# A change to a kernel

A Trainium2 kernel in Tile. Each change is traced through the code before it is run; then its result is given, and at the end why.

## The inputs

From the reference program:

~~~python
D_MODEL = 1024
BATCH = 1
SEQ = 512
DEPTH = 1
HEAD_DIM = 64
RET_HEADS = 8
NSA_HEADS = 8
NSA_KV_HEADS = 2
NSA_GROUP = NSA_HEADS // NSA_KV_HEADS
D_RET = RET_HEADS * HEAD_DIM
D_NSA = NSA_HEADS * HEAD_DIM
D_MIX = D_RET + D_NSA
D_KV = NSA_KV_HEADS * HEAD_DIM
N_BRANCH = 3
RET_CHUNK = 128
ROPE_THETA = 10000.0
CMP_BLOCK = 32
CMP_STRIDE = 16
CMP_HIDDEN = 256
SLC_BLOCK = 64
SLC_TOPK = 16
SLC_QBLOCK = 64
WIN_SIZE = 512
WIN_QBLOCK = 128
EPS = 1e-6
NEG = -1e30
FORCE_BONUS = 1e4
IN_WIDTHS = (D_RET, D_RET, D_RET, D_RET,
             D_NSA, D_NSA,
             D_KV, D_KV, D_KV, D_KV, D_KV, D_KV,
             N_BRANCH * NSA_HEADS)
D_IN = sum(IN_WIDTHS)
SPLIT_POINTS = [int(s) for s in np.cumsum(IN_WIDTHS)[:-1]]
kernel_name = "hymba_retnet_nsa_layer"
_first_inputs = setup_inputs
_narrow_inputs = setup_inputs
~~~

The reference program's inputs, by name, type and shape:

~~~text
x: float32 [1, 512, 1024]
norm_w: float32 [1, 1024]
w_in: float32 [1, 1024, 3864]
ret_norm_w: float32 [1, 8, 64]
q_norm_w: float32 [1, 64]
k_norm_cmp: float32 [1, 64]
k_norm_slc: float32 [1, 64]
k_norm_win: float32 [1, 64]
cmp_pos_k: float32 [1, 32, 64]
cmp_w1_k: float32 [1, 2048, 256]
cmp_w2_k: float32 [1, 256, 64]
cmp_pos_v: float32 [1, 32, 64]
cmp_w1_v: float32 [1, 2048, 256]
cmp_w2_v: float32 [1, 256, 64]
b_gate: float32 [1, 24]
w_out: float32 [1, 1024, 1024]
~~~

## The kernel

This version passes the check below.

~~~python
from contextlib import ExitStack
import numpy as np
import concourse.bass as bass
import concourse.tile as tile
from concourse import mybir
from concourse._compat import with_exitstack
F32 = mybir.dt.float32
F32R = mybir.dt.float32r
AF = mybir.ActivationFunctionType
ALU = mybir.AluOpType
AX = mybir.AxisListType
P = 128
T = 512
NT = 4
DM = 1024
KT = 8
HD = 64
EPS = 1e-6
NEG = -1e30
NCMP = 31
RQ, RK, RV, RG, NQ, NG, CK, SK, WK, GL = 0, 512, 1024, 1536, 2048, 2560, 3072, 3328, 3584, 3840
FILL_A = 1250.0
FILL_R0 = 2000.0
FILL_R1 = 2000.0
C_NEG = 0
C_CAU = C_NEG + 128
C_CMK = C_CAU + 128
C_ROWV = C_CMK + 128
C_BLK = C_ROWV + 4
C_FOLD = C_BLK + 4
C_COS = C_FOLD + 64
C_SIN = C_COS + 128
C_GQ = C_SIN + 256
C_GK = C_GQ + 32
C_END = C_GK + 32
R_QW, R_KC, R_KS, R_KW, R_BG = 0, 64, 128, 192, 256
R_END = 280
def shape_constants():
    c = np.zeros((P, C_END), np.float32)
    p = np.arange(P)
    c[:, C_NEG:C_NEG + 128] = np.where(p[None, :] <= p[:, None], 0.0, NEG)
    c[:, C_CAU:C_CAU + 128] = (p[None, :] >= p[:, None])
    n = np.arange(32)
    for i in range(NT):
        t = i * P + p
        ok = (16 * n[None, :] + 31 <= t[:, None]) & (n[None, :] < NCMP)
        c[:, C_CMK + 32 * i:C_CMK + 32 * i + 32] = np.where(ok, 0.0, NEG)
        c[:, C_ROWV + i] = t >= 31
    c[:, C_BLK:C_BLK + 4] = (p[:, None] // 32 == np.arange(4)[None, :])
    c[:, C_FOLD:C_FOLD + 64] = (p[:, None] % 64 == np.arange(64)[None, :])
    half = HD // 2
    ex = (np.arange(half, dtype=np.float32) / np.float32(half)).astype(np.float64)
    inv = (10000.0 ** (-ex)).astype(np.float32)
    t = np.arange(T, dtype=np.float32)
    ang = (t[:, None] * inv[None, :]).astype(np.float32).astype(np.float64)
    cos, sin = np.cos(ang), np.sin(ang)
    sin2 = np.concatenate([-sin, sin], 1)
    lg = np.log1p(-np.exp2(-5.0 - np.arange(8))).astype(np.float32).astype(np.float64)
    gq = np.exp(lg[None, :] * (np.arange(T) + 1.0)[:, None])
    gk = np.exp(-lg[None, :] * (np.arange(T) + 1.0)[:, None]) * HD ** -0.5
    for off, a in ((C_COS, cos), (C_SIN, sin2), (C_GQ, gq), (C_GK, gk)):
        w = a.shape[1]
        c[:, off:off + NT * w] = a.reshape(NT, P, w).transpose(1, 0, 2).reshape(P, NT * w)
    return c
@with_exitstack
def layer_kernel(ctx: ExitStack, tc: tile.TileContext, x, norm_w, w_in, w_out, ret_w, rowp, colp,
                 w1k, w2k, w1v, w2v, idc, cst, out):
    nc = tc.nc
    sb = ctx.enter_context(tc.tile_pool(name="sb", bufs=1))
    ps = ctx.enter_context(tc.tile_pool(name="ps", bufs=1, space=bass.MemoryType.PSUM))
    cnt = [0]
    SBB = {"B": 8, "P": 2, "raw": 2, "wh": 4, "wl": 4, "hlh": 3, "qn": 2, "sq": 3, "oS": 3, "kn": 2,
           "PTh": 2, "PTl": 2, "ss": 4, "rs": 4, "ss8": 3, "rs8": 3, "sm4": 3, "r4": 3, "mx4": 4}
    PSB = {"acc": 3, "S": 2, "T": 2, "O": 1}
    use = {}
    def S(shape, tag, dt=F32):
        use[tag] = max(use.get(tag, 0), int(np.prod(shape[1:])) * 4 * SBB.get(tag, 1))
        cnt[0] += 1
        return sb.tile(shape, dt, tag=tag, name=f"{tag}_{cnt[0]}", bufs=SBB.get(tag, 1))
    def PS(tag):
        cnt[0] += 1
        return ps.tile([P, 512], F32, tag="ps" + tag, name=f"ps{tag}_{cnt[0]}", bufs=PSB[tag])
    def mm(o, lhsT, rhs, start, stop):
        nc.tensor.matmul(o, lhsT, rhs, start=start, stop=stop)
    def f(ap):
        return ap.bitcast(F32)
    def bc(ap, d):
        return ap[:, :, None].to_broadcast([P, ap.shape[1], d])
    V, A, G = nc.vector, nc.scalar, nc.gpsimd
    units = []
    def add_units(src, c0, us, how):
        v = src.rearrange("(k p) c -> p k c", p=P)
        for a, u in enumerate(us):
            units.append((v[:, 4 * u:4 * u + 4, c0:c0 + 256], how[2 * a:2 * a + 2]))
    STREAM = [(w_in, CK, "PPVV"), (w_in, SK, "VPVP"), (w1k, 0, "VPVPVPVP"), (w_in, NQ, "VPVP"),
              (w1v, 0, "VPVPVPVP"), (w_in, WK, "VPVP"),
              (w_in, NG, "PPPP"), (w_in, NQ + 256, "PPVP"), (w_in, NG + 256, "PPPP"), (w_in, RK, "PVPV"),
              (w_in, RQ, "VVPV"), (w_in, RV, "PVPP"), (w_in, RG, "PPPP"), (w_in, RG + 256, "PPPP"),
              (w_in, RV + 256, "PPPP"), (w_in, RK + 256, "PVPV"), (w_in, RQ + 256, "VVPV")]
    for src, c0, how in STREAM:
        add_units(src, c0, range(len(how) // 2), how)
    for u in range(2):
        for c0 in range(0, DM, 256):
            add_units(w_out, c0, [u], "PV")
    raws = []
    ready = []
    pos = [0, 0]
    def load_unit():
        if pos[0] < len(units):
            raw = S([P, 4, 256], "raw")
            ap, how = units[pos[0]]
            nc.sync.dma_start(raw, ap)
            pos[0] += 1
            raws.append((raw, how))
    def prep_unit():
        if not raws:
            load_unit()
        raw, how = raws.pop(0)
        for a in range(2):
            wh = S([P, 2, 256], "wh", F32R)
            wl = S([P, 2, 256], "wl", F32R)
            r = raw[:, 2 * a:2 * a + 2]
            A.copy(wh, r)
            eng = V if how[a] == "V" else G
            eng.tensor_tensor(wl, r, f(wh), op=ALU.subtract)
            ready.append((wh, wl))
    def next_unit():
        while len(ready) < 3 and (raws or pos[0] < len(units)):
            prep_unit()
        return ready.pop(0)
    xr = x.rearrange("(t p) c -> t p c", p=P)
    xs = [S([P, 1024], "B") for _ in range(NT)]
    identt = S([P, P], "ident")
    nwr = S([1, 1024], "P")
    nc.sync.dma_start(xs[0], xr[0])
    nc.scalar.dma_start(identt, idc)
    nc.scalar.dma_start(nwr, norm_w)
    nc.sync.dma_start(xs[1], xr[1])
    load_unit()
    nc.sync.dma_start(xs[2], xr[2])
    nc.sync.dma_start(xs[3], xr[3])
    load_unit()
    cs = S([P, C_END], "cst")
    nc.sync.dma_start(cs, cst)
    ident = identt[:, :]
    fold = cs[:, C_FOLD:C_FOLD + 64]
    mhalf = S([P, 8], "mhalf")
    G.memset(mhalf, -0.5)
    ones = S([1, P], "ones")
    G.memset(ones, 1.0)
    nwp = [PS("S"), PS("S")]
    for b in range(2):
        mm(nwp[b], ones, nwr[:, 512 * b:512 * b + 512], True, True)
    hTh = S([P, KT, T], "hTh", F32R)
    hTl = S([P, KT, T], "hTl", F32R)
    identr = S([P, P], "identr", F32R)
    for i in range(NT):
        xt = xs[i]
        xn = S([P, 1024], "B")
        ss = S([P, 1], "ss")
        A.activation(xn, xt, AF.Square, accum_out=ss)
        rs = S([P, 1], "rs")
        V.tensor_scalar(ss, ss, 1.0 / DM, EPS, op0=ALU.mult, op1=ALU.add)
        G.tensor_tensor(rs, ss, mhalf[:, 0:1], op=ALU.pow)
        for b in range(2):
            V.scalar_tensor_tensor(xn[:, 512 * b:512 * b + 512], xt[:, 512 * b:512 * b + 512], rs, nwp[b],
                                   op0=ALU.mult, op1=ALU.mult)
        for b in range(2):
            tp = PS("T")
            for k in range(4):
                nc.tensor.transpose(tp[:, k * 128:k * 128 + 128], xn[:, (4 * b + k) * 128:(4 * b + k + 1) * 128], ident)
            tv = tp.rearrange("p (k t) -> p k t", k=4)
            dh = hTh[:, 4 * b:4 * b + 4, i * P:i * P + P]
            A.copy(dh, tv)
            V.tensor_tensor(hTl[:, 4 * b:4 * b + 4, i * P:i * P + P], tv, f(dh), op=ALU.subtract)
    V.tensor_copy(identr, ident)
    rowb = S([P, R_END], "rowb")
    nc.sync.dma_start(rowb, rowp[0:1, :].to_broadcast([P, R_END]))
    colb = S([P, 32], "colb")
    nc.sync.dma_start(colb, colp)
    w2t = S([P, 2, 2, 64], "w2t")
    nc.sync.dma_start(w2t[:, 0], w2k.rearrange("(k p) d -> p k d", p=P))
    nc.sync.dma_start(w2t[:, 1], w2v.rearrange("(k p) d -> p k d", p=P))
    kwq = S([P, 3, 64], "kwq")
    V.scalar_tensor_tensor(
        kwq, rowb[:, R_KC:R_KC + 192].rearrange("p (b d) -> p b d", b=3), 8.0,
        rowb[:, None, R_QW:R_QW + 64].to_broadcast([P, 3, 64]), op0=ALU.mult, op1=ALU.mult)
    def hh_(k):
        return hTh[:, k, :]
    def hl_(k):
        return hTl[:, k, :]
    def part(bank, b, ts, u, wh, wl, lh, ll, first, last):
        for kk in range(2):
            k = 2 * u + kk
            for t in ts:
                o = bank[:, t * 256:t * 256 + 256]
                lt = slice((2 * b + t) * P, (2 * b + t + 1) * P)
                mm(o, lh(k)[:, lt], wh[:, kk], first and kk == 0 and t == ts[0], False)
                mm(o, lh(k)[:, lt], wl[:, kk], False, False)
                mm(o, ll(k)[:, lt], wh[:, kk], False, last and kk == 1 and t == ts[-1])
    def proj(evac, lh=hh_, ll=hl_, us=(0, 1, 2, 3)):
        banks = [None, None]
        for u in us:
            w = next_unit()
            for b in range(2):
                if u == us[0]:
                    banks[b] = PS("acc")
                part(banks[b], b, (0, 1), u, *w, lh, ll, u == us[0], u == us[-1])
                if u == us[-1]:
                    evac(b, banks[b])
                yield 1280
    def proj_tile_major(evac):
        us = [next_unit() for _ in range(4)]
        for b in range(2):
            bank = PS("acc")
            for t in range(2):
                for u in range(4):
                    part(bank, b, (t,), u, *us[u], hh_, hl_, t == 0 and u == 0, t == 1 and u == 3)
            evac(b, bank)
            yield 5120
    def drain(g):
        for _ in g:
            pass
    fillers = []
    credit = [0.0]
    def fill(ns):
        credit[0] += ns
        while credit[0] > 0 and fillers:
            try:
                credit[0] -= next(fillers[0])
            except StopIteration:
                fillers.pop(0)
    def rms_scale(src, n):
        sq = S([P, 512], "sq")
        w = n * 64
        sv = sq[:, :w]
        if len(src.shape) == 4:
            sv = sv.rearrange("p (a n d) -> p a n d", a=src.shape[1], d=64)
        else:
            sv = sv.rearrange("p (n d) -> p n d", d=64)
        A.activation(sv, src, AF.Square)
        ss = S([P, 8], "ss8")
        V.reduce_sum(ss[:, :n], sq[:, :w].rearrange("p (n d) -> p n d", d=64), axis=AX.X)
        V.tensor_scalar(ss[:, :n], ss[:, :n], HD * EPS, None, op0=ALU.add)
        rs = S([P, 8], "rs8")
        G.tensor_tensor(rs[:, :n], ss[:, :n], mhalf[:, :n], op=ALU.pow)
        return rs[:, :n]
    def split_transpose_k(src, evac):
        n = src.shape[1]
        hlh = S([P, 4, 3, 64], "hlh", F32R)
        A.copy(hlh[:, :n, 0:3:2, :], src[:, :, None, :].to_broadcast([P, n, 2, 64]))
        G.tensor_tensor(hlh[:, :n, 1], src, f(hlh[:, :n, 0]), op=ALU.subtract)
        return hlh
    ckv = S([P, NT, 256], "yr")
    def ck_evac(b, bank):
        A.copy(ckv[:, 2 * b:2 * b + 2], bank.rearrange("p (t c) -> p t c", t=2))
    drain(proj_tile_major(ck_evac))
    kTg = [S([P, 2, 2, T], "B", F32R) for _ in range(2)]
    qTg = [S([P, 4, T], "B", F32R) for _ in range(2)]
    VHL = S([P, NT, 2, 2, 2, 64], "B", F32R)
    def kv_evac(br):
        def go(b, bank):
            v = bank.rearrange("p (t s g d) -> p t s g d", t=2, s=2, g=2)
            rs = rms_scale(v[:, :, 0], 4)
            kn = S([P, 4, 64], "kn")
            rsb = rs.rearrange("p (t g) -> p t g", t=2)[:, :, :, None].to_broadcast([P, 2, 2, 64])
            V.tensor_tensor(kn.rearrange("p (t g) d -> p t g d", t=2), v[:, :, 0], rsb, op=ALU.mult)
            dh = VHL[:, 2 * b:2 * b + 2, br, :, 0, :]
            A.copy(dh, v[:, :, 1])
            V.tensor_tensor(VHL[:, 2 * b:2 * b + 2, br, :, 1, :], v[:, :, 1], f(dh), op=ALU.subtract)
            G.tensor_tensor(kn, kn, kwq[:, None, 1 + br].to_broadcast([P, 4, 64]), op=ALU.mult)
            hlh = split_transpose_k(kn, None)
            for g in range(2):
                tp = PS("T")
                for t in range(2):
                    for s in range(2):
                        c = s * 256 + t * 128
                        nc.tensor.transpose(tp.bitcast(F32R)[:, c:c + 128], hlh[:, 2 * t + g, s:s + 2, :], identr)
                V.tensor_copy(kTg[g][:, br, :, 256 * b:256 * b + 256], tp.rearrange("p (s c) -> p s c", s=2))
        return go
    def q_split_transpose(src, dst, b):
        for t in range(2):
            hlh = S([P, 4, 3, 64], "hlh", F32R)
            s4 = src[:, 4 * t:4 * t + 4]
            A.copy(hlh[:, :, 0], s4)
            G.tensor_tensor(hlh[:, :, 1], s4, f(hlh[:, :, 0]), op=ALU.subtract)
            tp = PS("T")
            for h in range(4):
                nc.tensor.transpose(tp.bitcast(F32R)[:, h * 128:h * 128 + 128], hlh[:, h, 0:2, :], identr)
            A.copy(dst[:, :, (2 * b + t) * P:(2 * b + t + 1) * P], tp.rearrange("p (h c) -> p h c", h=4))
    def q_evac(g):
        def go(b, bank):
            v = bank.rearrange("p (n d) -> p n d", d=64)
            rs = rms_scale(v, 8)
            qn = S([P, 8, 64], "qn")
            V.tensor_tensor(qn, v, bc(rs, 64), op=ALU.mult)
            q_split_transpose(qn, qTg[g], b)
        return go
    kcT = S([P, 2, 64], "kcT", F32R)
    VCh = S([P, 2, 4, 64], "VCh", F32R)
    VCl = S([P, 2, 4, 64], "VCl", F32R)
    xbs = [None, None]
    def compress_in(kv):
        tp = PS("T")
        for t in range(NT):
            nc.tensor.transpose(tp[:, t * 128:t * 128 + 128], ckv[:, t, kv * 128:kv * 128 + 128], ident)
        kv2 = S([P, 2, 256], "sq")
        tv = tp.rearrange("p (m r) -> p r m", r=2)
        for g in range(2):
            for r in range(2):
                dst, src = kv2[r * 64:r * 64 + 64, g, :], tv[g * 64:g * 64 + 64, r, :]
                if r == 0:
                    A.copy(dst, src)
                else:
                    V.tensor_copy(dst, src)
        xbf = S([P, 16, 2, 32], "P")
        G.memset(xbf[:, :, :, 31:32], 0.0)
        for a in range(2):
            src = kv2.rearrange("p g (m b) -> p b g m", b=8)[:, :, :, a:a + 31]
            pe = colb[:, 16 * kv + 8 * a:16 * kv + 8 * a + 8][:, :, None, None].to_broadcast([P, 8, 2, 31])
            V.tensor_tensor(xbf[:, 8 * a:8 * a + 8, :, 0:31], src, pe, op=ALU.add)
        xb = S([P, 16, 2, 64], "B", F32R)
        xv = xbf.rearrange("p j g n -> p j (g n)")
        A.copy(xb[:, :, 0], xv)
        G.tensor_tensor(xb[:, :, 1], xv, f(xb[:, :, 0]), op=ALU.subtract)
        xbs[kv] = xb
    def compress(kv):
        xb = xbs[kv]
        hp = PS("acc")
        for u in range(8):
            wh, wl = next_unit()
            for kk in range(2):
                j = 2 * u + kk
                mm(hp[:, :256], xb[:, j], wh[:, kk], j == 0, False)
                mm(hp[:, :256], xb[:, j], wl[:, kk], False, j == 15)
        h1 = S([64, 3, 256], "hlh")
        A.copy(h1[:, 0], hp[64:128, :256])
        V.tensor_tensor(h1[:, 1], hp[0:64, :256], h1[:, 0], op=ALU.add)
        A.activation(h1[:, 0], h1[:, 1], AF.Tanh, scale=0.5)
        V.scalar_tensor_tensor(h1[:, 2], h1[:, 0], 1.0, h1[:, 1], op0=ALU.add, op1=ALU.mult)
        tp2 = PS("T")
        for k in range(2):
            nc.tensor.transpose(tp2[:, k * 64:k * 64 + 64], h1[:, 2, k * 128:k * 128 + 128], ident[:64, :64])
        if kv == 0:
            h1T = S([P, 2, 64], "h1T")
            A.activation(h1T, tp2[:, :128].rearrange("p (k n) -> p k n", k=2), AF.Copy, scale=0.5)
            kp = PS("T")
            for k in range(2):
                mm(kp[:64, :64], h1T[:, k], w2t[:, 0, k], k == 0, k == 1)
            sqc = S([64, 64], "sqc")
            ssc = S([64, 1], "ssc")
            A.activation(sqc, kp[:64, :64], AF.Square, accum_out=ssc)
            V.tensor_scalar(ssc, ssc, HD * EPS, None, op0=ALU.add)
            rsc = S([64, 1], "rsc")
            G.tensor_tensor(rsc, ssc, mhalf[:64, 0:1], op=ALU.pow)
            kcn = S([64, 64], "kcn")
            V.scalar_tensor_tensor(kcn, kp[:64, :64], rsc, kwq[:64, 0], op0=ALU.mult, op1=ALU.mult)
            kch = S([64, 3, 64], "kch", F32R)
            V.tensor_copy(kch[:, 0], kcn)
            V.tensor_copy(kch[:, 2], kcn)
            V.tensor_tensor(kch[:, 1], kcn, f(kch[:, 0]), op=ALU.subtract)
            tp3 = PS("T")
            for s in range(2):
                nc.tensor.transpose(tp3.bitcast(F32R)[:, s * 64:s * 64 + 64], kch[:, s:s + 2, :], identr[:64, :64])
            A.copy(kcT, tp3[:, :128].rearrange("p (s n) -> p s n", s=2))
        else:
            h1R = S([P, 4, 4, 32], "qn")
            A.activation(h1R, tp2[:, :128].rearrange("p (a n) -> p a n", a=4)[:, :, None, :]
                         .to_broadcast([P, 4, 4, 32]), AF.Copy, scale=0.5)
            vp = PS("T")
            for g in range(2):
                for k in range(2):
                    mm(vp[:, g * 64:g * 64 + 64], h1R[:, 2 * k + g], w2t[:, 1, k], k == 0, k == 1)
            vcf = S([P, 2, 4, 64], "qn")
            for g in range(2):
                V.tensor_tensor(
                    vcf[:, g], vp[:, None, g * 64:g * 64 + 64].to_broadcast([P, 4, 64]),
                    cs[:, C_BLK:C_BLK + 4, None].to_broadcast([P, 4, 64]), op=ALU.mult)
            A.copy(VCh, vcf)
            G.tensor_tensor(VCl, vcf, f(VCh), op=ALU.subtract)
    compress_in(0)
    compress_in(1)
    drain(proj(kv_evac(0)))
    compress(0)
    drain(proj(q_evac(0)))
    compress(1)
    drain(proj(kv_evac(1)))
    glr = S([P, KT, 24], "qn")
    nc.sync.dma_start(glr, w_in.rearrange("(k p) c -> p k c", p=P)[:, :, GL:GL + 24])
    glw = S([P, KT, 128], "B", F32R)
    G.memset(f(glw), 0.0)
    A.copy(glw[:, :, 0:24], glr)
    G.tensor_tensor(glw[:, :, 64:88], glr, f(glw[:, :, 0:24]), op=ALU.subtract)
    gps = PS("acc")
    for k in range(KT):
        mm(gps, glw[:, k], hTh[:, k], k == 0, False)
        mm(gps, glw[:, k], hTl[:, k], False, k == KT - 1)
    gsb = S([P, 512], "oS")
    A.copy(gsb, gps)
    gtp = PS("T")
    for t in range(NT):
        nc.tensor.transpose(gtp[:, t * 128:t * 128 + 128], gsb[:, t * 128:t * 128 + 128], ident)
    gv = gtp.rearrange("p (t c) -> p t c", t=NT)
    gate = S([P, NT, 24], "gate")
    V.tensor_tensor(gate, gv[:, :, 0:24], rowb[:, None, R_BG:R_BG + 24].to_broadcast([P, NT, 24]), op=ALU.add)
    V.tensor_tensor(gate, gv[:, :, 64:88], gate, op=ALU.add)
    A.activation(gate, gate, AF.Tanh, scale=0.5)
    V.tensor_scalar(gate, gate, 0.5, 0.5, op0=ALU.mult, op1=ALU.add)
    V.tensor_tensor(gate[:, :, 0:8], gate[:, :, 0:8],
                    cs[:, C_ROWV:C_ROWV + 4, None].to_broadcast([P, 4, 8]), op=ALU.mult)
    PcT = [None, None]
    def cmp_attention(g):
        sc = PS("S")
        for i in range(NT):
            for h in range(4):
                c = i * 128 + h * 32
                for s in range(2):
                    mm(sc[:, c:c + 32], qTg[g][:, h, i * P:i * P + P], kcT[:, s, g * 32:g * 32 + 32], s == 0, s == 1)
        yield 900
        pc = S([P, NT, 4, 32], "qn")
        pcf = pc.rearrange("p i h n -> p (i h) n")
        V.tensor_tensor(pc, sc.rearrange("p (i h n) -> p i h n", i=NT, h=4),
                        cs[:, C_CMK:C_CMK + 128].rearrange("p (i n) -> p i n", i=NT)[:, :, None, :]
                        .to_broadcast([P, NT, 4, 32]), op=ALU.add)
        mx = S([P, 16], "mxc")
        V.tensor_reduce(mx, pcf, axis=AX.X, op=ALU.max)
        G.tensor_tensor(pcf, pcf, bc(mx, 32), op=ALU.subtract)
        A.activation(pc, pc, AF.Exp)
        sm = S([P, 16], "smc")
        V.reduce_sum(sm, pcf, axis=AX.X)
        V.reciprocal(sm, sm)
        V.tensor_tensor(sm.rearrange("p (i h) -> p i h", i=NT), sm.rearrange("p (i h) -> p i h", i=NT),
                        gate[:, :, 4 * g:4 * g + 4], op=ALU.mult)
        G.tensor_tensor(pcf, pcf, bc(sm, 32), op=ALU.mult)
        tp = PS("T")
        for i in range(NT):
            nc.tensor.transpose(tp[:, i * P:i * P + P], pc[:, i], ident)
        pt = S([P, 2, 512], "PcT", F32R)
        A.copy(pt[:, 0], tp)
        V.tensor_tensor(pt[:, 1], tp, f(pt[:, 0]), op=ALU.subtract)
        PcT[g] = pt
        yield 430
    def silu2(bank, dst):
        th = S([P, 512], "sq")
        A.activation(th, bank, AF.Tanh, scale=0.5)
        V.scalar_tensor_tensor(dst, th.rearrange("p (t c) -> p t c", t=2), 1.0,
                               bank.rearrange("p (t c) -> p t c", t=2), op0=ALU.add, op1=ALU.mult)
    yn = S([P, NT, 512], "yn")
    def ng_evac(hf):
        def go(b, bank):
            silu2(bank, yn[:, 2 * b:2 * b + 2, 256 * hf:256 * hf + 256])
        return go
    rkT, rqT, rV = {}, {}, {}
    yr = []
    def rope(bank, b, hf, goff):
        v = bank.rearrange("p (t h d) -> p t h d", t=2, h=4)
        xg = S([P, 2, 4, 64], "qn")
        gt = cs[:, goff:goff + 32].rearrange("p (t h) -> p t h", t=4)[:, 2 * b:2 * b + 2, 4 * hf:4 * hf + 4]
        V.tensor_tensor(xg, v, gt[:, :, :, None].to_broadcast([P, 2, 4, 64]), op=ALU.mult)
        co = cs[:, C_COS:C_COS + 128].rearrange("p (t d) -> p t d", t=4)[:, 2 * b:2 * b + 2]
        si = cs[:, C_SIN:C_SIN + 256].rearrange("p (t d) -> p t d", t=4)[:, 2 * b:2 * b + 2]
        t1 = S([P, 2, 4, 64], "sq")
        t2 = S([P, 2, 4, 64], "sq")
        for t in range(2):
            G.tensor_tensor(t1[:, t].rearrange("p h (r d) -> p (h r) d", r=2),
                            xg[:, t].rearrange("p h (r d) -> p (h r) d", r=2),
                            co[:, t, None, :].to_broadcast([P, 8, 32]), op=ALU.mult)
        G.tensor_tensor(t2[:, :, :, 0:32], xg[:, :, :, 32:64],
                        si[:, :, None, 0:32].to_broadcast([P, 2, 4, 32]), op=ALU.mult)
        G.tensor_tensor(t2[:, :, :, 32:64], xg[:, :, :, 0:32],
                        si[:, :, None, 32:64].to_broadcast([P, 2, 4, 32]), op=ALU.mult)
        G.tensor_tensor(xg, t1, t2, op=ALU.add)
        return xg.rearrange("p t h d -> p (t h) d")
    def rk_evac(hf):
        def go(b, bank):
            if b == 0:
                rkT[hf] = [S([P, 2, 2, T], "B", F32R) for _ in range(2)]
            kr = rope(bank, b, hf, C_GK)
            hl = [split_transpose_k(kr[:, 4 * t:4 * t + 4], None) for t in range(2)]
            for h in range(4):
                tp = PS("T")
                for t in range(2):
                    for s in range(2):
                        c = s * 256 + t * 128
                        nc.tensor.transpose(tp.bitcast(F32R)[:, c:c + 128], hl[t][:, h, s:s + 2, :], identr)
                dst = rkT[hf][h // 2][:, h % 2, :, 256 * b:256 * b + 256]
                if h % 2:
                    A.copy(dst, tp.rearrange("p (s c) -> p s c", s=2))
                else:
                    V.tensor_copy(dst, tp.rearrange("p (s c) -> p s c", s=2))
        return go
    def rq_evac(hf):
        def go(b, bank):
            if b == 0:
                rqT[hf] = S([P, 4, T], "B", F32R)
            q_split_transpose(rope(bank, b, hf, C_GQ), rqT[hf], b)
        return go
    def rv_evac(hf):
        def go(b, bank):
            if b == 0:
                rV[hf] = S([P, NT, 4, 2, 64], "B", F32R)
            v = bank.rearrange("p (t h d) -> p t h d", t=2, h=4)
            for t in range(2):
                dh = rV[hf][:, 2 * b + t, :, 0, :]
                A.copy(dh, v[:, t])
                V.tensor_tensor(rV[hf][:, 2 * b + t, :, 1, :], v[:, t], f(dh), op=ALU.subtract)
        return go
    rwt = {}
    def rg_evac(hf):
        def go(b, bank):
            if not yr:
                yr.append(S([P, NT, 512], "yr"))
            if b == 0:
                rwt[hf] = S([P, 256], "rw")
                nc.sync.dma_start(rwt[hf], ret_w[0:1, 256 * hf:256 * hf + 256].to_broadcast([P, 256]))
            dst = yr[0][:, 2 * b:2 * b + 2, 256 * hf:256 * hf + 256]
            silu2(bank, dst)
            G.tensor_tensor(dst, dst, rwt[hf][:, None, :].to_broadcast([P, 2, 256]), op=ALU.mult)
        return go
    state = {}
    def stage_a(g, i, br):
        qs = slice(i * P, i * P + P)
        w = (i + 1) * P
        nh = 4 if i == 0 else 2 if i == 1 else 1
        pt = S([P, 4, w], "P")
        sm = S([P, 4], "sm4")
        state[g, i, br] = (pt, sm)
        for h0 in range(0, 4, nh):
            sp = PS("S")
            for a in range(nh):
                for s in range(2):
                    mm(sp[:, a * w:a * w + w], qTg[g][:, h0 + a, qs], kTg[g][:, br, s, :w], s == 0, s == 1)
            sv = sp[:, :nh * w].rearrange("p (a w) -> p a w", a=nh)
            dg = sv[:, :, w - P:w]
            V.tensor_tensor(dg, dg, cs[:, None, C_NEG:C_NEG + P].to_broadcast([P, nh, P]), op=ALU.add)
            mx = S([P, 4], "mx4")
            V.tensor_reduce(mx[:, :nh], sv, axis=AX.X, op=ALU.max, negate=True)
            for a in range(nh):
                A.activation(pt[:, h0 + a], sv[:, a], AF.Exp, bias=mx[:, a:a + 1], accum_out=sm[:, h0 + a:h0 + a + 1])
            yield 1.0 * nh * w / 512
    def stage_b(g, i, br):
        pt, sm = state.pop((g, i, br))
        r = S([P, 4], "r4")
        V.reciprocal(r, sm)
        V.tensor_tensor(r, r, gate[:, i, 8 + 8 * br + 4 * g:12 + 8 * br + 4 * g], op=ALU.mult)
        for h in range(4):
            V.tensor_scalar(pt[:, h], pt[:, h], r[:, h:h + 1], None, op0=ALU.mult)
        if br == 0:
            state["po"] = PS("O")
        po = state["po"]
        for j in range(i + 1):
            tp = PS("T")
            for h in range(4):
                nc.tensor.transpose(tp[:, h * 128:h * 128 + 128], pt[:, h, j * P:j * P + P], ident)
            ph = S([P, 512], "PTh", F32R)
            pl = S([P, 512], "PTl", F32R)
            A.copy(ph, tp)
            V.tensor_tensor(pl, tp, f(ph), op=ALU.subtract)
            lv = VHL[:, j, br, g]
            mm(po, lv, ph, br == 0 and j == 0, False)
            mm(po, lv, pl, False, br == 1 and j == i)
            yield 1.0
        if br == 1:
            oS = S([P, 512], "oS")
            A.copy(oS, po)
            pend.append((g, i, oS))
    pend = []
    def fin_tile():
        g, i, oS = pend.pop(0)
        fin = PS("T")
        vch, vcl = VCh[:, g], VCl[:, g]
        pch, pcl = PcT[g][:, 0, i * P:i * P + P], PcT[g][:, 1, i * P:i * P + P]
        mm(fin[:, :256], pch, vch, True, False)
        mm(fin[:, :256], pch, vcl, False, False)
        mm(fin[:, :256], pcl, vch, False, False)
        for h in range(4):
            mm(fin[:, h * 64:h * 64 + 64], oS[:, h * P:h * P + P], fold, False, h == 3)
        yv = yn[:, i, g * 256:g * 256 + 256]
        V.scalar_tensor_tensor(yv, fin[:, :256], 0.5, yv, op0=ALU.mult, op1=ALU.mult)
    marks = set()
    def mark(m):
        marks.add(m)
        return
        yield
    fillers += [cmp_attention(0), proj(ng_evac(0)), mark("g0"),
                proj(q_evac(1)), proj(ng_evac(1)), proj(rk_evac(0)), proj(rq_evac(0)), mark("f0")]
    later = [cmp_attention(1), mark("g1"), proj(rv_evac(0)), proj(rg_evac(0)), proj(rg_evac(1)), proj(rv_evac(1))]
    FA = FILL_A
    prev = None
    for g in range(2):
        if g == 1:
            fillers += later
        for i in range(NT):
            for br in range(2):
                sa = stage_a(g, i, br)
                sb_ = stage_b(*prev) if prev else iter(())
                done = 0
                while done < 2:
                    done = 0
                    for st in (sa, sb_):
                        c = next(st, None)
                        if c is None:
                            done += 1
                        else:
                            fill(FA * c)
                while pend and f"g{pend[0][0]}" in marks:
                    fin_tile()
                prev = (g, i, br)
    for c in stage_b(*prev):
        fill(FA * c)
    while fillers:
        fill(1e9)
    credit[0] = 0.0
    while pend:
        fin_tile()
    def y_transpose(src, dh, dl, kts):
        n = len(kts)
        m = 4 // n
        for t0 in range(0, NT, m):
            tp = PS("T")
            for a, k in enumerate(kts):
                for t in range(m):
                    c = (a * m + t) * 128
                    nc.tensor.transpose(tp[:, c:c + 128], src[:, t0 + t, k * 128:k * 128 + 128], ident)
            tv = tp.rearrange("p (k c) -> p k c", k=n)
            d1 = dh[:, kts[0]:kts[0] + n, t0 * P:(t0 + m) * P]
            A.copy(d1, tv)
            V.tensor_tensor(dl[:, kts[0]:kts[0] + n, t0 * P:(t0 + m) * P], tv, f(d1), op=ALU.subtract)
    ynh = S([P, 4, T], "P", F32R)
    ynl = S([P, 4, T], "P", F32R)
    y_transpose(yn, ynh, ynl, [0, 1, 2, 3])
    yrt = []
    def ret_pair(hf, hp):
        fin = PS("T")
        for hh in range(2):
            h = 2 * hp + hh
            po = PS("O")
            for j in range(NT):
                n = T - j * P
                sp = PS("S")
                for s in range(2):
                    mm(sp[:, :n], rkT[hf][hp][:, hh, s, j * P:j * P + P], rqT[hf][:, h, j * P:], s == 0, s == 1)
                V.tensor_tensor(sp[:, :P], sp[:, :P], cs[:, C_CAU:C_CAU + P], op=ALU.mult)
                ph = S([P, 512], "PTh", F32R)
                pl = S([P, 512], "PTl", F32R)
                A.copy(ph[:, :n], sp[:, :n])
                V.tensor_tensor(pl[:, :n], sp[:, :n], f(ph[:, :n]), op=ALU.subtract)
                mm(po[:, j * P:], rV[hf][:, j, h], ph[:, :n], j == 0, False)
                mm(po[:, j * P:], rV[hf][:, j, h], pl[:, :n], False, j == NT - 1)
                yield n / 512
            oS = S([P, 512], "oS")
            A.copy(oS, po)
            for t in range(NT):
                c = hh * 256 + t * 64
                mm(fin[:, c:c + 64], oS[:, t * P:t * P + P], fold, True, True)
        fv = fin.rearrange("p (n d) -> p n d", d=64)
        rs = rms_scale(fv, 8)
        on = S([P, 8, 64], "qn")
        V.tensor_tensor(on, fv, bc(rs, 64), op=ALU.mult)
        for hh in range(2):
            c = 256 * hf + 128 * hp + 64 * hh
            V.scalar_tensor_tensor(yr[0][:, :, c:c + 64], on[:, 4 * hh:4 * hh + 4], 4.0, yr[0][:, :, c:c + 64],
                                   op0=ALU.mult, op1=ALU.mult)
    xo = x.rearrange("(t p) c -> p t c", p=P)
    oo = out.rearrange("(t p) c -> p t c", p=P)
    part_sb = []
    def out1_evac(c):
        def go(b, bank):
            if not part_sb:
                part_sb.extend(S([P, 2, 1024], "B") for _ in range(2))
            dst = part_sb[b][:, :, 256 * c:256 * c + 256]
            nc.sync.dma_start(dst, xo[:, 2 * b:2 * b + 2, 256 * c:256 * c + 256])
            V.tensor_tensor(dst, bank.rearrange("p (t c) -> p t c", t=2), dst, op=ALU.add)
        return go
    def out2_evac(c):
        def go(b, bank):
            dst = part_sb[b][:, :, 256 * c:256 * c + 256]
            V.tensor_tensor(dst, bank.rearrange("p (t c) -> p t c", t=2), dst, op=ALU.add)
            nc.sync.dma_start(oo[:, 2 * b:2 * b + 2, 256 * c:256 * c + 256], dst)
        return go
    fillers += [proj(rk_evac(1)), proj(rq_evac(1))]
    for hp in range(2):
        for c in ret_pair(0, hp):
            fill(FILL_R0 * c)
    while fillers:
        fill(1e9)
    credit[0] = 0.0
    for c in range(4):
        fillers.append(proj(out1_evac(c), lambda k: ynh[:, k], lambda k: ynl[:, k], (0, 1)))
    yrh = yrl = None
    for hp in range(2):
        for c in ret_pair(1, hp):
            fill(FILL_R1 * c)
        if hp == 0:
            yrh = S([P, 4, T], "B", F32R)
            yrl = S([P, 4, T], "B", F32R)
            y_transpose(yr[0], yrh, yrl, [0, 1])
        y_transpose(yr[0], yrh, yrl, [2 + hp])
    while fillers:
        fill(1e9)
    for c in range(4):
        drain(proj(out2_evac(c), lambda k: yrh[:, k - 4], lambda k: yrl[:, k - 4], (2, 3)))
    print("SBUF", sum(use.values()) / 1024, {k: v / 1024 for k, v in use.items() if v >= 512})
def kernel(x, norm_w, w_in, ret_norm_w, q_norm_w, k_norm_cmp, k_norm_slc, k_norm_win,
           cmp_pos_k, cmp_w1_k, cmp_w2_k, cmp_pos_v, cmp_w1_v, cmp_w2_v, b_gate, w_out):
    import concourse.bacc as _bacc
    from concourse.bass_utils import run_bass_kernel_spmd as _run
    a = lambda v: np.ascontiguousarray(np.asarray(v))
    wo = a(w_out)[0].reshape(2, 512, DM)
    pos = [a(v)[0].reshape(16, 128).T for v in (cmp_pos_k, cmp_pos_v)]
    arrays = {
        "x": a(x)[0],
        "norm_w": a(norm_w).reshape(1, DM),
        "w_in": a(w_in)[0],
        "w_out": np.ascontiguousarray(np.concatenate([wo[1], wo[0]], 0)),
        "ret_w": a(ret_norm_w).reshape(1, 512),
        "rowp": np.concatenate([a(v).reshape(1, -1) for v in
                                (q_norm_w, k_norm_cmp, k_norm_slc, k_norm_win, b_gate)], 1),
        "colp": np.ascontiguousarray(np.concatenate(pos, 1)),
        "w1k": a(cmp_w1_k)[0], "w2k": a(cmp_w2_k)[0],
        "w1v": a(cmp_w1_v)[0], "w2v": a(cmp_w2_v)[0],
        "idc": np.eye(P, dtype=np.float32),
        "cst": shape_constants(),
    }
    nc = _bacc.Bacc("TRN2", target_bir_lowering=False, num_devices=1)
    args = [nc.dram_tensor(n, v.shape, mybir.dt.from_np(v.dtype), kind="ExternalInput").ap()
            for n, v in arrays.items()]
    args.append(nc.dram_tensor("out", (T, DM), F32, kind="ExternalOutput").ap())
    with tile.TileContext(nc, schedule_with_timeline_sim=True) as tc:
        layer_kernel(tc, *args)
    r = _run(nc, [arrays], core_ids=[0])
    return r.results[0]["out"].reshape(1, T, DM)
~~~

## The check

Each version is built for the chip and then run in the instruction-level simulator with its race detector on. The run must end, and the outputs must be finite and agree with the reference within bounds. A version can fail by a data race, a semaphore race, a deadlock, NaN or inf, wrong values, a read of memory that it has not written, or a refusal by the build. The simulator fills memory that was never written with NaN and refuses most reads of bytes that still belong to an earlier tile. Tile gives a tile its slot at its first write; tiles of one tag take their slots in the order in which the code first writes them, while other ready work may be reordered; a deadlock over slots is found when the kernel is built. The race detector takes semaphore waits and drains, with what follows from them, as order. Queue order serves between TensorE's matmuls and transposes, except in the row-tile case below; on another engine it does not order a compute instruction's write after an earlier compute instruction's read, whatever the distance. It also counts as data races, when nothing orders them, two engines on one PSUM bank and 32-partition quadrant, reads included; two matmuls from different row tiles of one tiling mode into one bank and quadrant; and two Pool instructions in which different Q7 cores both read or both write the same 16 partitions, the cores being counted from each operand's start partition. A wait on an engine's compute instruction covers its earlier compute instructions. Most reads of SBUF or PSUM bytes last written under another tensor's name are refused, padding included.

## Change 1, to the kernel above

~~~diff
--- before.py
+++ after.py
@@ -19,9 +19,9 @@
 NEG = -1e30
 NCMP = 31
 RQ, RK, RV, RG, NQ, NG, CK, SK, WK, GL = 0, 512, 1024, 1536, 2048, 2560, 3072, 3328, 3584, 3840
-FILL_A = 1250.0
-FILL_R0 = 2000.0
-FILL_R1 = 2000.0
+FILL_A = (1400.0, 1000.0)
+FILL_R = 500.0
+FILL_R1 = 500.0
 C_NEG = 0
 C_CAU = C_NEG + 128
 C_CMK = C_CAU + 128
@@ -69,8 +69,8 @@
     sb = ctx.enter_context(tc.tile_pool(name="sb", bufs=1))
     ps = ctx.enter_context(tc.tile_pool(name="ps", bufs=1, space=bass.MemoryType.PSUM))
     cnt = [0]
-    SBB = {"B": 8, "P": 2, "raw": 2, "wh": 4, "wl": 4, "hlh": 3, "qn": 2, "sq": 3, "oS": 3, "kn": 2,
-           "PTh": 2, "PTl": 2, "ss": 4, "rs": 4, "ss8": 3, "rs8": 3, "sm4": 3, "r4": 3, "mx4": 4}
+    SBB = {"B": 8, "P": 2, "raw": 2, "wh": 4, "wl": 4, "hlh": 3, "qn": 2, "sq": 3, "oS": 2, "kn": 2,
+           "PTh": 2, "PTl": 2, "on": 1, "ss": 4, "rs": 4, "ss8": 3, "rs8": 3, "sm4": 3, "r4": 3, "mx4": 4}
     PSB = {"acc": 3, "S": 2, "T": 2, "O": 1}
     use = {}
     def S(shape, tag, dt=F32):
@@ -92,13 +92,18 @@
         v = src.rearrange("(k p) c -> p k c", p=P)
         for a, u in enumerate(us):
             units.append((v[:, 4 * u:4 * u + 4, c0:c0 + 256], how[2 * a:2 * a + 2]))
-    STREAM = [(w_in, CK, "PPVV"), (w_in, SK, "VPVP"), (w1k, 0, "VPVPVPVP"), (w_in, NQ, "VPVP"),
-              (w1v, 0, "VPVPVPVP"), (w_in, WK, "VPVP"),
-              (w_in, NG, "PPPP"), (w_in, NQ + 256, "PPVP"), (w_in, NG + 256, "PPPP"), (w_in, RK, "PVPV"),
-              (w_in, RQ, "VVPV"), (w_in, RV, "PVPP"), (w_in, RG, "PPPP"), (w_in, RG + 256, "PPPP"),
-              (w_in, RV + 256, "PPPP"), (w_in, RK + 256, "PVPV"), (w_in, RQ + 256, "VVPV")]
-    for src, c0, how in STREAM:
-        add_units(src, c0, range(len(how) // 2), how)
+    def add_pair(sa, sb_):
+        for u in range(2):
+            for (src, c0, u0, how) in (sa, sb_):
+                add_units(src, c0, [u0 + u], how[2 * u:2 * u + 2])
+    add_units(w_in, CK, (0, 1), "PPVV")
+    add_pair((w_in, SK, 0, "VPVP"), (w1k, 0, 0, "VVVV"))
+    add_pair((w_in, NQ, 0, "VPVP"), (w1k, 0, 2, "VVVV"))
+    add_pair((w_in, WK, 0, "VPVP"), (w1v, 0, 0, "VVVV"))
+    add_pair((w_in, NG, 0, "PPPP"), (w1v, 0, 2, "VPVP"))
+    for c0, how in ((NQ + 256, "PPVP"), (NG + 256, "PPPP"), (RK, "PVVP"), (RQ, "VVVP"), (RV, "PVPP"),
+                    (RG, "PPPP"), (RG + 256, "PPPP"), (RV + 256, "PPPP"), (RK + 256, "VVVP"), (RQ + 256, "VVVP")):
+        add_units(w_in, c0, (0, 1), how)
     for u in range(2):
         for c0 in range(0, DM, 256):
             add_units(w_out, c0, [u], "PV")
@@ -326,13 +331,14 @@
         xbs[kv] = xb
     def compress(kv):
         xb = xbs[kv]
-        hp = PS("acc")
+        hp = PS("SO"[kv])
         for u in range(8):
             wh, wl = next_unit()
             for kk in range(2):
                 j = 2 * u + kk
                 mm(hp[:, :256], xb[:, j], wh[:, kk], j == 0, False)
                 mm(hp[:, :256], xb[:, j], wl[:, kk], False, j == 15)
+            yield 430
         h1 = S([64, 3, 256], "hlh")
         A.copy(h1[:, 0], hp[64:128, :256])
         V.tensor_tensor(h1[:, 1], hp[0:64, :256], h1[:, 0], op=ALU.add)
@@ -378,19 +384,32 @@
                     cs[:, C_BLK:C_BLK + 4, None].to_broadcast([P, 4, 64]), op=ALU.mult)
             A.copy(VCh, vcf)
             G.tensor_tensor(VCl, vcf, f(VCh), op=ALU.subtract)
-    compress_in(0)
-    compress_in(1)
-    drain(proj(kv_evac(0)))
-    compress(0)
-    drain(proj(q_evac(0)))
-    compress(1)
-    drain(proj(kv_evac(1)))
     glr = S([P, KT, 24], "qn")
     nc.sync.dma_start(glr, w_in.rearrange("(k p) c -> p k c", p=P)[:, :, GL:GL + 24])
     glw = S([P, KT, 128], "B", F32R)
     G.memset(f(glw), 0.0)
     A.copy(glw[:, :, 0:24], glr)
     G.tensor_tensor(glw[:, :, 64:88], glr, f(glw[:, :, 0:24]), op=ALU.subtract)
+    def inter(pa, pb):
+        live = True
+        while live:
+            live = False
+            for gen, n in ((pa, 4), (pb, 2)):
+                for _ in range(n):
+                    v = next(gen, None)
+                    if v is not None:
+                        live = True
+                        yield v
+    def take(gen, n):
+        for _ in range(n):
+            v = next(gen, None)
+            if v is None:
+                return
+            yield v
+    cgen = [compress(0), compress(1)]
+    compress_in(0)
+    compress_in(1)
+    drain(inter(proj(kv_evac(0)), take(cgen[0], 4)))
     gps = PS("acc")
     for k in range(KT):
         mm(gps, glw[:, k], hTh[:, k], k == 0, False)
@@ -408,6 +427,8 @@
     V.tensor_scalar(gate, gate, 0.5, 0.5, op0=ALU.mult, op1=ALU.add)
     V.tensor_tensor(gate[:, :, 0:8], gate[:, :, 0:8],
                     cs[:, C_ROWV:C_ROWV + 4, None].to_broadcast([P, 4, 8]), op=ALU.mult)
+    drain(inter(proj(q_evac(0)), cgen[0]))
+    drain(inter(proj(kv_evac(1)), take(cgen[1], 4)))
     PcT = [None, None]
     def cmp_attention(g):
         sc = PS("S")
@@ -577,42 +598,6 @@
             mm(fin[:, h * 64:h * 64 + 64], oS[:, h * P:h * P + P], fold, False, h == 3)
         yv = yn[:, i, g * 256:g * 256 + 256]
         V.scalar_tensor_tensor(yv, fin[:, :256], 0.5, yv, op0=ALU.mult, op1=ALU.mult)
-    marks = set()
-    def mark(m):
-        marks.add(m)
-        return
-        yield
-    fillers += [cmp_attention(0), proj(ng_evac(0)), mark("g0"),
-                proj(q_evac(1)), proj(ng_evac(1)), proj(rk_evac(0)), proj(rq_evac(0)), mark("f0")]
-    later = [cmp_attention(1), mark("g1"), proj(rv_evac(0)), proj(rg_evac(0)), proj(rg_evac(1)), proj(rv_evac(1))]
-    FA = FILL_A
-    prev = None
-    for g in range(2):
-        if g == 1:
-            fillers += later
-        for i in range(NT):
-            for br in range(2):
-                sa = stage_a(g, i, br)
-                sb_ = stage_b(*prev) if prev else iter(())
-                done = 0
-                while done < 2:
-                    done = 0
-                    for st in (sa, sb_):
-                        c = next(st, None)
-                        if c is None:
-                            done += 1
-                        else:
-                            fill(FA * c)
-                while pend and f"g{pend[0][0]}" in marks:
-                    fin_tile()
-                prev = (g, i, br)
-    for c in stage_b(*prev):
-        fill(FA * c)
-    while fillers:
-        fill(1e9)
-    credit[0] = 0.0
-    while pend:
-        fin_tile()
     def y_transpose(src, dh, dl, kts):
         n = len(kts)
         m = 4 // n
@@ -626,12 +611,10 @@
             d1 = dh[:, kts[0]:kts[0] + n, t0 * P:(t0 + m) * P]
             A.copy(d1, tv)
             V.tensor_tensor(dl[:, kts[0]:kts[0] + n, t0 * P:(t0 + m) * P], tv, f(d1), op=ALU.subtract)
-    ynh = S([P, 4, T], "P", F32R)
-    ynl = S([P, 4, T], "P", F32R)
-    y_transpose(yn, ynh, ynl, [0, 1, 2, 3])
     yrt = []
     def ret_pair(hf, hp):
-        fin = PS("T")
+        on = S([P, 8, 64], "on")
+        sq = S([P, 512], "sq")
         for hh in range(2):
             h = 2 * hp + hh
             po = PS("O")
@@ -650,17 +633,71 @@
                 yield n / 512
             oS = S([P, 512], "oS")
             A.copy(oS, po)
+            fin = PS("T")
             for t in range(NT):
-                c = hh * 256 + t * 64
-                mm(fin[:, c:c + 64], oS[:, t * P:t * P + P], fold, True, True)
-        fv = fin.rearrange("p (n d) -> p n d", d=64)
-        rs = rms_scale(fv, 8)
-        on = S([P, 8, 64], "qn")
-        V.tensor_tensor(on, fv, bc(rs, 64), op=ALU.mult)
+                mm(fin[:, t * 64:t * 64 + 64], oS[:, t * P:t * P + P], fold, True, True)
+            fv = fin[:, :256].rearrange("p (n d) -> p n d", d=64)
+            A.activation(sq[:, hh * 256:hh * 256 + 256], fin[:, :256], AF.Square)
+            V.tensor_copy(on[:, 4 * hh:4 * hh + 4], fv)
+            yield 0.1
+        ss = S([P, 8], "ss8")
+        V.reduce_sum(ss, sq.rearrange("p (n d) -> p n d", d=64), axis=AX.X)
+        V.tensor_scalar(ss, ss, HD * EPS, None, op0=ALU.add)
+        rs = S([P, 8], "rs8")
+        G.tensor_tensor(rs, ss, mhalf, op=ALU.pow)
+        V.tensor_tensor(on, on, bc(rs, 64), op=ALU.mult)
         for hh in range(2):
             c = 256 * hf + 128 * hp + 64 * hh
             V.scalar_tensor_tensor(yr[0][:, :, c:c + 64], on[:, 4 * hh:4 * hh + 4], 4.0, yr[0][:, :, c:c + 64],
                                    op0=ALU.mult, op1=ALU.mult)
+    marks = set()
+    def mark(m):
+        marks.add(m)
+        return
+        yield
+    fillers += [inter(proj(ng_evac(0)), cgen[1]), cmp_attention(0), mark("g0"),
+                proj(q_evac(1)), proj(ng_evac(1)), proj(rk_evac(0)), proj(rq_evac(0)), mark("f0")]
+    later = [cmp_attention(1), mark("g1"), proj(rv_evac(0)), mark("r0"), proj(rg_evac(0)), proj(rg_evac(1)),
+             proj(rv_evac(1)), mark("q1"), proj(rk_evac(1)), proj(rq_evac(1))]
+    def ret0():
+        for hp in range(2):
+            yield from ret_pair(0, hp)
+    r0 = ret0()
+    prev = None
+    for g in range(2):
+        if g == 1:
+            fillers += later
+        for i in range(NT):
+            for br in range(2):
+                sa = stage_a(g, i, br)
+                sb_ = stage_b(*prev) if prev else iter(())
+                done = 0
+                while done < 2:
+                    done = 0
+                    for st in (sa, sb_):
+                        c = next(st, None)
+                        if c is None:
+                            done += 1
+                        else:
+                            fill(FILL_A[g] * c)
+                            if "r0" in marks and br == 1:
+                                if next(r0, None) is not None:
+                                    fill(FILL_R)
+                while pend and f"g{pend[0][0]}" in marks:
+                    fin_tile()
+                prev = (g, i, br)
+    for c in stage_b(*prev):
+        fill(FILL_A[1] * c)
+    for c in r0:
+        fill(FILL_R * c)
+    while fillers:
+        fill(1e9)
+    credit[0] = 0.0
+    while pend:
+        fin_tile()
+    ynh = S([P, 4, T], "P", F32R)
+    ynl = S([P, 4, T], "P", F32R)
+    y_transpose(yn, ynh, ynl, [0, 1, 2, 3])
     xo = x.rearrange("(t p) c -> p t c", p=P)
     oo = out.rearrange("(t p) c -> p t c", p=P)
     part_sb = []
@@ -678,13 +715,6 @@
             V.tensor_tensor(dst, bank.rearrange("p (t c) -> p t c", t=2), dst, op=ALU.add)
             nc.sync.dma_start(oo[:, 2 * b:2 * b + 2, 256 * c:256 * c + 256], dst)
         return go
-    fillers += [proj(rk_evac(1)), proj(rq_evac(1))]
-    for hp in range(2):
-        for c in ret_pair(0, hp):
-            fill(FILL_R0 * c)
-    while fillers:
-        fill(1e9)
-    credit[0] = 0.0
     for c in range(4):
         fillers.append(proj(out1_evac(c), lambda k: ynh[:, k], lambda k: ynl[:, k], (0, 1)))
     yrh = yrl = None
~~~

### Trace

1. The hunks, in diff order.
- Fill constants: `FILL_A` becomes a pair, and `FILL_R` and `FILL_R1` become 500.
- `SBB`: tag "oS" goes from 3 to 2 slots, and a new tag "on" has 1.
- Stream: `add_pair` interleaves projection units with `w1k`/`w1v` units.
- `compress`: `hp = PS("SO"[kv])`, so kv 0 uses tag S and kv 1 uses tag O. It is now a generator.
- Order: the `glr`/`glw` block moves ahead of `compress_in`; `inter`, `take` and `cgen` are new.
- `ret_pair`: `fin` is per head, `on` is SBUF of its own tag, `sq` is shared by two heads, and there is a new `yield 0.1`.
- Attention loop: moved below `ret_pair`. It advances `r0` inside itself when `"r0" in marks and br == 1`. The later standalone retention loop for half 0 is removed.

2. Does the stream order match the consumption order? `inter` draws 4 values from `proj` and then 2 from `compress`. Each `proj` unit gives two yields (b = 0, 1), so 4 yields are units 0 and 1. `next_unit` for unit u is called on the b = 0 step, so `inter` consumes proj u0, u1, then w1 u0, u1. The stream built by `add_pair` is proj u0, w1 u0, proj u1, w1 u1. These differ at the second unit.

3. Step 2 needs a check of the loop `for gen, n in ((pa, 4), (pb, 2))`. A `proj` has 4 entries in `us=(0, 1, 2, 3)`, and one raw DMA covers 4 k-tiles and yields two ready pairs. A stream unit is therefore two consumed pairs, so 4 `proj` yields equal one raw unit. Two `compress` yields are two pairs, also one raw unit. The order is proj raw 0, w1 raw 0, proj raw 1, w1 raw 1, as `add_pair` writes it. `take(cgen[0], 4)` covers w1k raw 0 and 1, and the next pair covers raw 2 and 3. Step 2 was wrong; the orders agree.

4. Tag B: is there room for `glw` earlier? First writes after the norm phase are `glw`, `xb` twice, `kTg` twice, `VHL` and `qTg` twice, which is 8 slots. `rkT[0]` (2) and `rqT[0]` reuse the slots of `glw` and the two `xb`, whose last readers are the gate matmuls and `compress`. `rV[0]` and `rV[1]` reuse `qTg[0]` and `kTg[0]`, last read in g = 0. This closes. SBUF grows by "on" at 2 KiB and loses one "oS" slot of 2 KiB, so there is no net growth.

5. `compress(1)` holds the only O slot while attention starts: is that a cycle? Four yields remain, inside `inter(proj(ng_evac(0)), cgen[1])`, costing 10240 + 1720 = 11960. At 1400 per unit the tail runs on the ninth unit, in loop (0,1,1).
Before it, `stage_b(0,0,0)` and `stage_b(0,0,1)` each write one `PTh` tile, and both wait for O. A third, from (0,1,0), waits for a `PTh` slot. The tail reads `hp` through `A.copy(h1[:, 0], hp[64:128, :256])` and the add after it. These need "hlh", "wh" and "wl", none of which waits on `PTh`. So `hp` frees O, and the chain drains. It closes.

6. Does `r0` really advance inside the attention loop? Loop g = 0 gives `stage_a` 20 units and `stage_b` 16, so 36 × 1400 = 50400. The first fillers cost 11960 + 1330 + 4 × 10240 = 54250, leaving 3850. To pass `mark("r0")`, g = 1 must also cover `cmp_attention(1)` (1330) and `proj(rv_evac(0))` (10240), 15420 in all.
Credits in g = 1 at 1000 per unit: i=0 br=0 gives 5, br=1 gives 2, i=1 br=0 gives 3, br=1 gives 4, reaching 14000. In i=2 br=0, the first `stage_a` yield (0.75) and the first `stage_b` yield (1) reach 15750. This exceeds 15420, so the mark is set there. `rkT[0]`, `rqT[0]` and `rV[0]` exist by then.

7. The first loop that advances `r0` is therefore g=1, i=2, br=1, with `sb_ = stage_b(1,2,0)`. O is free at its start in code order, since `stage_b(1,1,1)` ended in the preceding loop with `A.copy(oS, po)`. The order by hand, with "r" for `next(r0)`:
- `stage_a` part 0, then r1: `po = PS("O")`, j=0, `ph` and `pl` written, matmuls into the retention `po`.
- `stage_b` j=0: `state["po"] = PS("O")`, then `ph`/`pl`, then `mm(po, lv, ph, ...)`.
- r2: retention j=1.
- `stage_a` part 1, then r3: retention j=2.
- `stage_b` j=1: another `ph`/`pl`.
- r4: retention j=3.
- `stage_a` part 2, then r5: `A.copy(oS, po)`, the last read of the retention `po`.

8. Can two accumulators be open with `PSB = {"acc": 3, "S": 2, "T": 2, "O": 1}`? The retention `po` is first written at r1, so it owns O until the copy at r5. The attention `po` is first written after it, so its matmuls wait. That alone would be harmless if the remaining retention work could run. The tags it needs are S, `PTh`, `PTl` and, for the copy, "oS".

9. `PTh` has 2 slots. r1's `ph` is used and released by its matmuls. `stage_b` j=0's `ph` takes a slot and keeps it, because `mm(po, lv, ph, ...)` waits for O. r2 and r3 pass through the other slot, each released after its own matmuls into the already open retention `po`. Then `stage_b` j=1's `ph` takes that slot, and its matmul waits for O too. Both `PTh` slots are now held.
r4's `A.copy(ph[:, :n], sp[:, :n])` needs a third.

10. Could reordering save it? r4's `ph` comes after `stage_b` j=1's `ph` in the code, and first writes of a tag keep code order, so it cannot pass. The O slot likewise goes to the retention `po` first. The cycle is:
- r4's `ph` waits for a `stage_b` matmul to release `PTh`;
- that matmul waits for O;
- O waits for `A.copy(oS, po)`;
- that copy waits for the j=3 matmuls, which read r4's `ph`.
`PTl` shows the same count. Other ready work does not touch these edges.

11. Remaining places. In `ret_pair`, both halves of `sq` and `on` are written by hh = 0 and 1 before `V.reduce_sum` and the multiply by `rs`. `G.tensor_tensor(rs, ss, mhalf, ...)` has SBUF operands only, consistent with the Trainium skill's PSUM page, which bars GpSimd from PSUM. Per-head `fin` matmuls each start and stop on disjoint columns. No other fault shows.

12. Ranking: the slot cycle of steps 7 to 10 rests on code order and slot counts alone, so it holds on any schedule and is met when the kernel is built. The expected outcome is a deadlock over O and `PTh` in the loop g=1, i=2, br=1.

Verdict before the run: it deadlocks (chance of passing: 4 in 100).

### Result

The version deadlocked.

~~~text
DeadlockException: Deadlock detected!
Tile psO_573_2968 (needed by I-2978, InstMatmult from kernel.py::84) is waiting for a slot of tag 'psO' of pool 'ps' (bufs=1); all of that tag's slots are held by psO_568_2950.
Tile PTh_597_3075 (needed by I-3077, InstTensorCopy from kernel.py::629) is waiting for a slot of tag 'PTh' of pool 'sb' (bufs=2); all of that tag's slots are held by PTh_575_2974, PTh_591_3046.
Tile psS_618_3171 (needed by I-3172, InstMatmult from kernel.py::84) is waiting for a slot of tag 'psS' of pool 'ps' (bufs=2); all of that tag's slots are held by psS_596_3071, psS_614_3148.
Tile psacc_786_3991 (needed by I-3992, InstMatmult from kernel.py::84) is waiting for a slot of tag 'psacc' of pool 'ps' (bufs=3); all of that tag's slots are held by psacc_609_3123, psacc_617_3158, psacc_785_3978.
Tile wh_788_4030 (needed by I-4032, InstTensorCopy from kernel.py::128) is waiting for a slot of tag 'wh' of pool 'sb' (bufs=4); all of that tag's slots are held by wh_738_3772, wh_740_3776, wh_781_3970, wh_783_3974.
Tile raw_892_4472 (needed by I-4473, InstDMACopy from kernel.py::117) is waiting for a slot of tag 'raw' of pool 'sb' (bufs=2); all of that tag's slots are held by raw_787_4028, raw_820_4193.
Tile qn_793_4075 (needed by I-4076, InstTensorTensor from kernel.py::480) is waiting for a slot of tag 'qn' of pool 'sb' (bufs=2); all of that tag's slots are held by qn_762_3878, qn_771_3929.
If the tiles on a line above must be live at the same time, raise bufs= for their tag or give some of them another tag.
  line 759, in kernel: with tile.TileContext(nc, schedule_with_timeline_sim=True) as tc:
~~~

## Trying a fix

Steps 7 to 10 found it: `psO_568_2950` is the retention `po`, `psO_573_2968` the waiting attention `po`, `PTh_575_2974` and `PTh_591_3046` hold `stage_b`'s `ph`, `PTh_597_3075` is r4's. The two accumulators need separate slots; `acc` has one spare beside a projection's two banks.

~~~diff
--- before.py
+++ after.py
@@ -618,5 +618,5 @@
         for hh in range(2):
             h = 2 * hp + hh
-            po = PS("O")
+            po = PS("acc")
             for j in range(NT):
                 n = T - j * P
~~~

Each `proj` keeps at most two `acc` banks open and evacuates both before the next starts, so the retention `po` makes three, the tag's count. Tag O then serves attention alone, and both `PTh` slots drain. PSUM stays at eight banks. Across yields `ret_pair` keeps one `sq`; `rope` adds two, which fills three. `oS` peaks at two. A race behind the build stage remains the main risk, since no run has reached it. Chance of passing: 82 in 100.

The patched version passed the check.

The pass confirms that separate slots for the two accumulators close the cycle; it shows nothing of a chip, on which the patched version was not run. The patch cures the fault for the check and keeps retention inside attention. It gives up the spare `acc` bank during retention. Tag O does not serve attention alone, as the try has it: `compress(1)` still holds its one slot across the first attention steps. Step 5 closes that, because nothing that its last read of `hp` needs waits on `PTh`.

## Why change 1 failed

The deciding rule stands under "The check": tiles of one tag are first written in code order, so neither the accumulator nor the operand slot can be had by passing a waiting tile. The slot counts come from `PSB` and `SBB`. Before the change `ret_pair` ran after all attention, so the two users of O were never open together.

On a chip. The build stops while the instructions are being ordered, so no program exists and nothing reaches a chip.

The trace in hindsight. The verdict was right, and steps 7 to 10 decided it. Step 6 recounts: 36 × 1400 = 50400 against 54250, then 15420 needed and 15750 reached in g=1, i=2, br=0. The message does not name the loop; that count places it at i=2, br=1.

Step 2 is false: "These differ at the second unit." Four `proj` yields use two ready pairs, which is one raw unit, and two `compress` yields use one raw unit, so the orders agree. Step 3 corrects it.

The patched version keeps the stream order and `compress(1)` in tag O, and its pass supports steps 3 and 5.

To carry over. When a generator that holds an accumulator in a one-slot tag is interleaved with another user of that tag, check that each switch between the two falls where neither has its accumulator open, or give the two users separate slots, or count that the waiting user cannot fill the shared operand slots that the holder needs to finish, and that no tile of the waiting user whose first write waits for the accumulator comes in the code before a tile of the same tag that the holder needs to finish.
